# A change to a kernel

A Trainium2 kernel in raw Bass. Each change is traced through the code before it is run; then its result is given, and at the end why.

## The inputs

From the reference program:

~~~python
D_MODEL = 1024
BATCH = 1
SEQ = 512
DEPTH = 1
DEC_BATCH = 8
DEC_SEQ = 4
PAST_LEN = 4096
PAGE_SIZE = 128
RWKV_HEADS = 8
RWKV_HEAD_DIM = 64
RWKV_WIDTH = RWKV_HEADS * RWKV_HEAD_DIM
LORA_W = 64
LORA_A = 64
LORA_V = 32
LORA_G = 128
RWKV_SPLITS = (RWKV_WIDTH, 2 * RWKV_WIDTH, 3 * RWKV_WIDTH, 3 * RWKV_WIDTH + LORA_W, 3 * RWKV_WIDTH + LORA_W + LORA_A)
RWKV_COLS = 3 * RWKV_WIDTH + LORA_W + LORA_A + LORA_G
GN_EPS = RWKV_HEAD_DIM * 1e-5
CONV_WIDTH = 31
CONV_CH = 512
CONV_BUF = CONV_WIDTH - 1
N_MEM = 256
MEM_HEADS = 4
MEM_HEAD_DIM = 128
MEM_WIDTH = MEM_HEADS * MEM_HEAD_DIM
N_BRANCH = 3
OFF_GLU = RWKV_COLS
OFF_Q = OFF_GLU + 2 * CONV_CH
OFF_GATE = OFF_Q + MEM_WIDTH
IN_COLS = OFF_GATE + N_BRANCH * D_MODEL
N_EXPERTS = 128
TOP_K = 8
D_EXPERT = 256
D_SHARED = 256
ROUTED_SCALE = 2.5
MOE_BLOCK = 64
LN_EPS = 1e-5
ALPHA = (2 * DEPTH) ** 0.25
BETA = (8 * DEPTH) ** -0.25
kernel_name = 'rwkv7_conformer_memattn_moe_deepnorm_step'
~~~

The reference program's inputs, by name, type and shape:

~~~text
x_prompt: float32 [1, 512, 1024]
x_sample: float32 [8, 4, 1024]
state_wkv: float32 [1, 8, 8, 64, 64]
state_shift: float32 [1, 8, 1024]
state_conv: float32 [1, 8, 30, 512]
cache_mem_k: float32 [1, 8, 256, 4, 128]
cache_mem_v: float32 [1, 8, 256, 4, 128]
mem_prompt: float32 [1, 256, 1024]
w_in: float32 [1, 1024, 6400]
w_in_vmix: float32 [0, 1024, 32]
mu_shift: float32 [1, 1792]
mu_vmix: float32 [0, 32]
w0: float32 [1, 512]
w_up: float32 [1, 64, 512]
a0: float32 [1, 512]
a_up: float32 [1, 64, 512]
v0: float32 [0, 512]
v_up: float32 [0, 32, 512]
g_up: float32 [1, 128, 512]
k_k: float32 [1, 512]
k_a: float32 [1, 512]
r_k: float32 [1, 8, 64]
lnx_g: float32 [1, 512]
lnx_b: float32 [1, 512]
w_o_a: float32 [1, 512, 1024]
conv_w: float32 [1, 31, 512]
conv_b: float32 [1, 512]
cn_g: float32 [1, 512]
cn_b: float32 [1, 512]
w_o_b: float32 [1, 512, 1024]
w_mem_kv: float32 [1, 1024, 1024]
w_o_c: float32 [1, 512, 1024]
w_out: float32 [1, 1024, 1024]
ln1_g: float32 [1, 1024]
ln1_b: float32 [1, 1024]
ln2_g: float32 [1, 1024]
ln2_b: float32 [1, 1024]
w_router: float32 [1, 1024, 128]
b_router: float32 [1, 128]
w_e1: float32 [1, 128, 1024, 256]
w_e3: float32 [1, 128, 1024, 256]
w_e2: float32 [1, 128, 256, 1024]
w_s1: float32 [1, 1024, 256]
w_s3: float32 [1, 1024, 256]
w_s2: float32 [1, 256, 1024]
~~~

## The kernel

This version passes the check below. Parts that the changes do not touch are left out, as marked.

~~~python
from contextlib import ExitStack
import concourse.bass as bass
from concourse import mybir
F32 = mybir.dt.float32
U32 = mybir.dt.uint32
I32 = mybir.dt.int32
ALU = mybir.AluOpType
ACT = mybir.ActivationFunctionType
AX = mybir.AxisListType
ds = bass.ds
P = 128
D = 1024
KD = D // P
SEQ, BS, TS = 512, 8, 4
SB = TS + 1
NS = BS * SB
NT = SEQ + NS
HALF = NT // 2
W = 512
KW = W // P
HD = 64
CH = 64
NCH = SEQ // CH
TAPS = 31
BUF = TAPS - 1
NM = 256
MT = NM // P
MH = 4
RW = 3 * W + 64 + 64 + 128
N_RW, N_GLU, N_Q = RW // P, 2 * W // P, W // P
OFF_GLU, OFF_Q = RW, RW + 2 * W
OFF_GATE = OFF_Q + W
NE, TOPK, DE = 128, 8, 256
ALPHA = 2.0 ** 0.25
LN_EPS = 1e-5
GN_EPS = HD * 1e-5
RATE = 0.6065306597126334
ROUTED = 2.5
SLOTS = 64
FAR = 8192.0
TILES = [(i * P, P) for i in range(SEQ // P)] + [(SEQ, NS)]
NTT = len(TILES)
T_GLU, T_RW = 0, N_GLU
T_R, T_K, T_V, T_WA, T_G = T_RW, T_RW + KW, T_RW + 2 * KW, T_RW + 3 * KW, T_RW + 3 * KW + 1
T_Q = T_RW + N_RW
N_PROJ = T_Q + N_Q
PW = NT + 1
V_MU, V_W0, V_A0, V_KK, V_KA, V_RK, V_LG, V_LB, V_CB, V_CG, V_CBB = 0, 14, 18, 22, 26, 30, 34, 38, 42, 46, 50
N_VEC = 54
ARENA = 51976
WEXP = 6 * 1024
O_XT = 0
O_PROJ = O_XT + KD * NT
O_RATE = O_PROJ + N_PROJ * PW
O_AGATE = O_RATE + KW * NT
O_OUTG = O_AGATE + KW * NT
O_KKEY = O_OUTG + KW * NT
O_BKEY = O_KKEY + KW * NT
O_EXT = O_BKEY + KW * NT
O_EXS = O_EXT + KW * (SEQ + BUF)
O_CONV = O_EXS + KW * BS * (TS + BUF)
O_WBUF = O_CONV + KW * NT
O_TMP = O_WBUF + 2 * D
O_TOP = 38400
O_SPREAD = O_TOP + 2 * WEXP - P
assert O_TMP + KW + NT <= O_TOP
OUT_LOAD = 3
OUT_PROJECT = OUT_LOAD + 1 + BS + 2 * MT
OUT_WKV = OUT_PROJECT + 1
OUT_ALL = OUT_WKV + NTT
class Memory:
    def __init__(self, nc, ctx):
        self.nc, self.ctx, self.sems = nc, ctx, {}
        self.arena = self.sb("arena", [P, ARENA])
# ... lines 75 to 89 left out
        self.ps = [ctx.enter_context(nc.psum_tensor(f"bank{i}", [P, 512], F32)) for i in range(8)]
    def sb(self, name, shape, dt=F32):
        return self.ctx.enter_context(self.nc.sbuf_tensor(name, shape, dt))
    def sem(self, name):
        if name not in self.sems:
            self.sems[name] = self.nc.alloc_semaphore(name=name)
        return self.sems[name]
    def recycle(self, names):
        with self.nc.Block() as block:
            @block.gpsimd
            def _(pool):
                for name in names:
                    pool.sem_clear(self.sems[name])
        for name in names:
            self.nc.release_semaphore(self.sems.pop(name))
    def at(self, offset, *shape):
        n = 1
        for s in shape:
            n *= s
        assert offset + n <= ARENA
        v = self.arena[:, offset:offset + n]
        if len(shape) == 2:
            return v.rearrange("p (a b) -> p a b", a=shape[0])
        if len(shape) == 3:
            return v.rearrange("p (a b c) -> p a b c", a=shape[0], b=shape[1])
        if len(shape) == 4:
            return v.rearrange("p (a b c d) -> p a b c d", a=shape[0], b=shape[1], c=shape[2])
        return v
def sample_cols(ap):
    return ap.rearrange("p (b s) -> p b s", s=SB)[:, :, 1:SB]
def stage_load(nc, m, io):
# ... lines 121 to 125 left out
    exs = m.at(O_EXS, KW, BS, TS + BUF)
    ext = m.at(O_EXT, KW, SEQ + BUF)
    proj = m.at(O_PROJ, N_PROJ, PW)
    CR = BS * BUF // 2
# ... lines 130 to 144 left out
    with nc.Block() as block:
        @block.sync
        def _(sp):
            for i in range(NTT - 1):
                sp.dma_start(xtok[:, i, :], io["x_prompt"][0, i * P:(i + 1) * P, :]).then_inc(s_x[i], 16)
            sp.dma_start(xtok[0:NS:SB, NTT - 1, :], io["state_shift"][0]).then_inc(s_x[-1], 16)
            for t in range(TS):
                sp.dma_start(xtok[1 + t:NS:SB, NTT - 1, :], io["x_sample"][:, t, :]).then_inc(s_x[-1], 16)
            for u in range(2):
                sp.dma_start(m.at(O_WBUF, 2, KD, P)[:, u], io["w_in"][0].rearrange("(k p) n -> p k n", p=P)[:, :, OFF_GLU + u * P:OFF_GLU + (u + 1) * P])\
                  .then_inc(m.sem(f"w_in_loaded_{u}"), 16)
        @block.scalar
        def _(act):
            for at, name in ((V_MU, "mu_shift"), (V_W0, "w0"), (V_A0, "a0"), (V_KK, "k_k"), (V_KA, "k_a"),
                             (V_LG, "lnx_g"), (V_LB, "lnx_b"), (V_CB, "conv_b"), (V_CG, "cn_g"), (V_CBB, "cn_b")):
                v = io[name][0].rearrange("(j p) -> j p", p=P)
                act.dma_start(vrows[at:at + v.shape[0], :], v).then_inc(s_v, 16)
            act.dma_start(vrows[V_RK:V_RK + KW, :], io["r_k"][0].rearrange("(j h) n -> j (h n)", h=2)).then_inc(s_v, 16)
            act.dma_start(trows[0:TAPS * KW, :], io["conv_w"][0].rearrange("k (j p) -> (k j) p", p=P)).then_inc(s_v, 16)
            cs = io["state_conv"][0].rearrange("b i c -> (b i) c")
            for r in range(2):
                act.dma_start(crows[0:CR, r, :], cs[r * CR:(r + 1) * CR, :]).then_inc(s_cs, 16)
            act.dma_start(io["out_shift_p"][0], io["x_prompt"][:, SEQ - 1, :]).then_inc(m.sem("outputs_written"), 16)
            act.dma_start(io["out_shift_s"][0], io["x_sample"][:, TS - 1, :]).then_inc(m.sem("outputs_written"), 16)
            act.dma_start(io["out_conv_s"][0][:, 0:BUF - TS, :], io["state_conv"][0][:, TS:BUF, :])\
               .then_inc(m.sem("outputs_written"), 16)
        @block.gpsimd
        def _(pool):
# ... lines 173 to 222 left out
        def _(pe):
            pe.wait_ge(m.sem("identity_ready"), 1)
            for g, (sem, val, n, sources, _) in enumerate(groups):
                pe.wait_ge(sem, val)
                if g >= 8:
                    pe.wait_ge(s_e, g - 7)
                for k, src in enumerate(sources):
                    last = pe.transpose(m.ps[g % 8][:, k * n:(k + 1) * n] if src.shape[1] == P else None,
                                        src, m.ident[0:n, 0:n])
                last.then_inc(s_t, 1)
        @block.vector
        def _(dve):
            for g, (_, _, n, sources, out) in enumerate(groups):
                dve.wait_ge(s_t, g + 1)
                src = m.ps[g % 8][:, 0:n * len(sources)]
                if len(out.shape) == 3:
                    src = src.rearrange("p (k n) -> p k n", n=n)
                if len(out.shape) == 4:
                    src = src.rearrange("p (k b i) -> p k b i", k=KW, b=BS // 2)
                    for j in range(KW):
                        last = dve.tensor_copy(out[:, j], src[:, j])
                    last.then_inc(s_e, 1)
                    continue
                dve.tensor_copy(out, src).then_inc(s_e, 1)
            dve.wait_ge(s_e, len(groups))
            dve.memset(proj[:, :, 0:1], 0.0)
def stage_project(nc, m, io):
    xT, proj = m.at(O_XT, KD, NT), m.at(O_PROJ, N_PROJ, PW)
    ext, exs = m.at(O_EXT, KW, SEQ + BUF), m.at(O_EXS, KW, BS, TS + BUF)
    conv, wbuf, tmp = m.at(O_CONV, KW, NT), m.at(O_WBUF, 2, KD, P), m.at(O_TMP, NT)
    last_rows = m.at(O_TOP, 2, W)
    new_glu = m.at(O_TOP + 2 * W, KW, BS * TS)
    o = O_RATE
    memrow, memT = m.at(o, MT, D), m.at(o + MT * D, KD, NM)
    wkv = [m.at(o + 2 * MT * D + u * 4 * W, 4, W) for u in range(2)]
    kvrow = m.at(o + 2 * MT * D + 8 * W, MT, 2 * W)
    assert 3 * MT * D + 8 * W <= O_EXT - O_RATE
    w_in = io["w_in"][0].rearrange("(k p) n -> p k n", p=P)
    s_w = [m.sem(f"w_in_loaded_{u}") for u in range(2)]
# ... lines 262 to 264 left out
    with nc.Block() as block:
        @block.sync
        def _(sp):
            w_wa, w_g = m.at(O_LORA, W), m.at(O_LORA + W, W)
            sp.dma_start(w_wa[0:64, :], io["w_up"][0]).then_inc(m.sem("lora_weights"), 16)
            sp.dma_start(w_wa[64:128, :], io["a_up"][0]).then_inc(m.sem("lora_weights"), 16)
            sp.dma_start(w_g, io["g_up"][0]).then_inc(m.sem("lora_weights"), 16)
            for t0, tn, col in ((2, N_GLU - 2, OFF_GLU + 2 * P), (T_RW, N_RW, 0), (T_Q, N_Q, OFF_Q)):
                with sp.Fori(0, tn // 2) as i:
                    for u in range(2):
                        sp.wait_ge(s_mm, 2 * i + t0 + u - 1)
                        sp.dma_start(wbuf[:, u], w_in[:, :, ds((2 * i + u) * P + col, P)]).then_inc(s_w[u], 16)
            for t in range(MT):
                sp.dma_start(memrow[:, t, :], io["mem_prompt"][0, t * P:(t + 1) * P, :]).then_inc(m.sem("mem_loaded"), 16)
            w = io["w_mem_kv"][0].rearrange("(k p) n -> p k n", p=P)
            for n in range(4):
                if n >= 2:
                    sp.wait_ge(m.sem("mem_weights_used"), n - 1)
                sp.dma_start(wkv[n % 2], w[:, 4 * (n % 2):4 * (n % 2) + 4, (n // 2) * W:(n // 2 + 1) * W])\
                  .then_inc(m.sem(f"mem_weights_{n % 2}"), 16)
            sp.wait_ge(s_gc, 1)
            sp.dma_start(io["out_conv_p"][0, 0], last_rows[0:BUF, 0, :]).then_inc(m.sem("outputs_written"), 16)
            for b in range(BS):
                sp.dma_start(io["out_conv_s"][0, b, BUF - TS:BUF, :], last_rows[b * TS:(b + 1) * TS, 1, :])\
                  .then_inc(m.sem("outputs_written"), 16)
            sp.wait_ge(m.sem("mem_rows_copied"), 4)
            for t in range(MT):
                for x, name in enumerate(("out_mk", "out_mv")):
                    sp.dma_start(io[name][0, 0, t * P:(t + 1) * P].rearrange("m h d -> m (h d)"),
                                 kvrow[:, t, x * W:(x + 1) * W]).then_inc(m.sem("outputs_written"), 16)
            sp.wait_ge(m.sem("outputs_written"), 16 * OUT_PROJECT)
        @block.tensor
        def _(pe):
            with pe.Fori(0, N_PROJ // 2) as i:
                for u in range(2):
                    pe.wait_ge(s_w[u], 16 * i + 16)
                    pe.wait_ge(s_free, 2 * i + u + 1)
                    for k in range(KD):
                        for h in range(2):
                            mm = pe.matmul(m.ps[2 * u + h][:, 0:HALF], wbuf[:, u, k, :],
                                           xT[:, k, h * HALF:(h + 1) * HALF], start=(k == 0), stop=(k == KD - 1))
                    mm.then_inc(s_mm, 1)
            pe.wait_ge(s_glu, 1)
            for j in range(KW):
                pe.transpose(m.ps[4][0:BUF, j * P:(j + 1) * P], ext[:, j, SEQ:SEQ + BUF], m.ident[:, :])
            for j in range(KW):
                last = pe.transpose(m.ps[5][0:BS * TS, j * P:(j + 1) * P], new_glu[:, j, :], m.ident[:, :])
            last.then_inc(s_gt, 1)
            pe.wait_ge(m.sem("mem_loaded"), 32)
            pe.wait_ge(s_ev, N_PROJ)
            for g in range(4):
                for k in range(4):
                    c = 4 * (g % 2) + k
                    mm = pe.transpose(m.ps[g][:, k * P:(k + 1) * P], memrow[:, g // 2, c * P:(c + 1) * P], m.ident[:, :])
                mm.then_inc(m.sem("mem_turned"), 1)
            pe.wait_ge(m.sem("memT_ready"), 4)
            pe.wait_ge(s_gc, 1)
            for n in range(4):
                pe.wait_ge(m.sem(f"mem_weights_{n % 2}"), 16 * (n // 2 + 1))
                for t in range(MT):
                    for k in range(4):
                        mm = pe.matmul(m.ps[4 + 2 * (n // 2) + t][:, :], memT[:, 4 * (n % 2) + k, t * P:(t + 1) * P],
                                       wkv[n % 2][:, k, :], start=(n % 2 == 0 and k == 0), stop=(n % 2 == 1 and k == 3))
                mm.then_inc(m.sem("mem_weights_used"), 1)
        @block.scalar
        def _(act):
            act.sem_inc(s_free, 2)
            def copy_tiles(first, count, func):
                with act.Fori(0, count // 2) as i:
                    for u in range(2):
                        act.wait_ge(s_mm, 2 * i + first + u + 1)
                        act.activation(proj[:, ds(2 * i + first + u, 1), 1:1 + HALF], m.ps[2 * u][:, 0:HALF], func)
                        act.activation(proj[:, ds(2 * i + first + u, 1), 1 + HALF:PW], m.ps[2 * u + 1][:, 0:HALF], func)\
                           .then_inc(s_ev, 1)
                        act.wait_ge(s_ev, 2 * i + first + u + 1)
                        act.sem_inc(s_free, 1)
            copy_tiles(T_GLU, KW, ACT.Copy)
            copy_tiles(T_GLU + KW, KW, ACT.Sigmoid)
            copy_tiles(T_RW, N_RW + N_Q, ACT.Copy)
            act.wait_ge(s_gt, 1)
            act.activation(last_rows[0:BUF, 0, :], m.ps[4][0:BUF, :], ACT.Copy)
            act.activation(last_rows[0:BS * TS, 1, :], m.ps[5][0:BS * TS, :], ACT.Copy).then_inc(s_gc, 1)
            for g in range(4):
                act.wait_ge(m.sem("mem_turned"), g + 1)
                act.activation(memT[:, 4 * (g % 2):4 * (g % 2) + 4, (g // 2) * P:(g // 2 + 1) * P],
                               m.ps[g][:, :].rearrange("p (k n) -> p k n", k=4), ACT.Copy).then_inc(m.sem("memT_ready"), 1)
            for half in range(2):
                act.wait_ge(m.sem("mem_weights_used"), 2 * half + 2)
                for t in range(MT):
                    act.activation(kvrow[:, t, half * W:(half + 1) * W], m.ps[4 + 2 * half + t][:, :], ACT.Copy)\
                       .then_inc(m.sem("mem_rows_copied"), 1)
# ... lines 356 to 392 left out
O_UP = O_PROJ
O_DOWN = O_PROJ + KW * SEQ
O_BEFORE = O_EXT
SVALS = 6 * HD
O_SV = (O_PROJ + T_WA * PW, O_CONV - 2 * SVALS)
O_SVH = O_SV[0] + 2 * SVALS
O_SY = O_SV[1] - TS * HD // 2
O_SSTATE = O_WBUF + 1024
O_STMP = O_TOP + 2 * WEXP
O_MASKS = O_TOP + 3072
O_STATE = O_WBUF
O_PT = O_TOP + 5120
O_LORA = O_PT + KW * NT + KW * NS
O_PROWS = O_LORA + 2 * W + SEQ
assert O_PROWS + 6 * W <= O_SPREAD
assert O_SY >= O_EXT + KW * NT and O_SSTATE + HD * HD // 2 <= O_TOP
assert O_SVH + (TS + 1) * HD // 2 <= O_PROJ + (T_G + 1) * PW
def stage_prepare(nc, m, io):
    proj = m.at(O_PROJ, N_PROJ, PW)
# ... lines 412 to 414 left out
    up, down, before = m.at(O_UP, KW, SEQ), m.at(O_DOWN, KW, SEQ), m.at(O_BEFORE, KW, NT)
    cum, squares, factor = before, m.at(O_PT, KW, NT), m.at(O_PROWS, KW, NT)
    w_wa, w_g, restart = m.at(O_LORA, W), m.at(O_LORA + W, W), m.at(O_LORA + 2 * W, SEQ)
    one_ka, norm, decay_s = m.at(O_TMP, KW), m.at(O_TMP + KW, NT), m.at(O_PT + KW * NT, KW, NS)
    rows, spread = m.at(O_PROWS, 6, W), m.at(O_SPREAD, P)
    state, masks = m.at(O_STATE, KW, HD), m.at(O_MASKS, 5, HD)
    qri = [m.at(O_TOP + u * 768, KW, 3, HD) for u in range(2)]
    sem = m.sem
    s_lora, s_lc = sem("lora_product"), sem("lora_copied")
# ... lines 424 to 428 left out
        def _(sp):
            for q in range(6):
                sp.wait_ge(sem("sample_rows_copied"), q + 1)
                sp.dma_start(io["sample_vectors"][:, :, q, :].rearrange("h r i -> r h i"),
                             rows[0:NS, q, :].rearrange("r (h i) -> r h i", i=HD)).then_inc(sem("sample_vectors_out"), 16)
        @block.gpsimd
        def _(pool):
            pool.memset(restart, 1.0)
            pool.drain()
            pool.memset(restart[:, 0:SEQ:CH], 0.0).then_inc(sem("restart_ready"), 1)
            pool.drain()
            pool.memset(state, 0.0)
            for u in range(2):
                pool.tensor_copy(qri[u][:, :, 2, :], m.fold[:, :].rearrange("p (o c) -> p o c", o=1).to_broadcast([P, KW, HD]))
            for h in range(2):
                r = slice(h * HD, (h + 1) * HD)
                pool.drain()
                pool.tensor_copy(masks[r, 0, :], m.lower[r, r])
                pool.drain()
                pool.tensor_copy(masks[r, 1:3, :], m.upper[r, :, r])
            pool.drain()
            pool.memset(masks[:, 3:5, :], 1.0)
# ... lines 451 to 502 left out
        def _(act):
            act.activation(proj[0:64, T_WA, 1:PW], proj[0:64, T_WA, 1:PW], ACT.Tanh).then_inc(sem("rate_inputs"), 1)
            for j in range(KW):
                for x, (out, vec) in enumerate(((rate, V_W0), (agate, V_A0))):
                    g = 2 * j + x
                    act.wait_ge(s_lora, g + 1)
                    for h, (a, b) in enumerate(halves):
                        last = act.activation(out[:, j, a:b], m.ps[2 * (g % 4) + h][:, 0:HALF], ACT.Sigmoid,
                                              bias=m.vec[:, vec + j:vec + j + 1])
                    last.then_inc(s_lc, 1)
                if j == 0:
                    act.activation(proj[:, T_G, 1:PW], proj[:, T_G, 1:PW], ACT.Sigmoid).then_inc(sem("outgate_inputs"), 1)
            act.wait_ge(sem("key_sums_read"), 1)
            act.activation(norm, norm, ACT.Sqrt).then_inc(sem("key_roots"), 1)
            for j in range(KW):
                act.wait_ge(s_g, j + 1)
                for h, (a, b) in enumerate(halves):
                    last = act.activation(outg[:, j, a:b], m.ps[2 + 2 * (j % 3) + h][:, 0:HALF], ACT.Copy)
                last.then_inc(s_gc, 1)
            act.wait_ge(sem("rates_cumulated"), 4)
            act.activation(up, cum[:, :, 0:SEQ], ACT.Exp, scale=RATE)
            act.activation(down, cum[:, :, 0:SEQ], ACT.Exp, scale=-RATE)
            act.activation(decay_s, rate[:, :, SEQ:NT], ACT.Exp, scale=-RATE).then_inc(sem("sample_decay"), 1)
            act.wait_ge(sem("rates_before"), 1)
            act.drain()
            act.activation(before[:, :, 0:SEQ], squares[:, :, 0:SEQ], ACT.Exp, scale=-RATE)
            for q in range(6):
                act.wait_ge(sem("sample_rows"), q + 1)
                act.activation(rows[0:NS, q, :], m.ps[q][0:NS, :], ACT.Copy).then_inc(sem("sample_rows_copied"), 1)
        @block.vector
        def _(dve):
            for j in range(KW):
                dve.tensor_scalar(kkey[:, j, :], key[:, j, :], m.vec[:, V_KK + j:V_KK + j + 1], None, ALU.mult)
            dve.tensor_scalar(one_ka, m.vec[:, V_KA:V_KA + KW], -1.0, 1.0, ALU.mult, ALU.add)
            dve.drain()
            dve.tensor_tensor(squares, kkey, kkey, ALU.mult).then_inc(sem("key_squares"), 1)
            dve.wait_ge(sem("restart_ready"), 1)
            for j in range(KW):
                dve.wait_ge(s_lc, 2 * j + 1)
                dve.tensor_tensor_scan(cum[:, j, 0:SEQ], restart, rate[:, j, 0:SEQ], 0.0, ALU.mult, ALU.add)\
                   .then_inc(sem("rates_cumulated"), 1)
                dve.wait_ge(s_lc, 2 * j + 2)
                dve.tensor_scalar(factor[:, j, :], agate[:, j, :], m.vec[:, V_KA + j:V_KA + j + 1], one_ka[:, j:j + 1],
                                  ALU.mult, ALU.add)
                if j == 1:
                    dve.wait_ge(sem("key_sums"), 1)
                    for h, (a, b) in enumerate(halves):
                        last = dve.tensor_scalar(norm[:, a:b], m.ps[h][:, 0:HALF], 1e-24, None, ALU.max)
                    last.then_inc(sem("key_sums_read"), 1)
                dve.drain()
                dve.tensor_tensor(key[:, j, :], key[:, j, :], factor[:, j, :], ALU.mult)
            dve.wait_ge(sem("key_roots"), 1)
            dve.reciprocal(norm, norm).then_inc(sem("key_norms"), 1)
            dve.wait_ge(sem("key_sums"), 1)
            dve.tensor_tensor(squares[:, :, 0:SEQ], cum[:, :, 0:SEQ], rate[:, :, 0:SEQ], ALU.subtract)\
               .then_inc(sem("rates_before"), 1)
            for j in range(KW):
                dve.wait_ge(s_back, j + 1)
                for h, (a, b) in enumerate(halves):
                    last = dve.tensor_tensor(kkey[:, j, a:b], m.ps[(4, 6, 0, 2)[j] + h][:, 0:HALF], kkey[:, j, a:b], ALU.mult)
                last.then_inc(s_kk, 1)
            dve.drain()
            dve.tensor_tensor(factor, rec, key, ALU.mult)
            dve.drain()
            for j in range(KW):
                last = dve.tensor_scalar(factor[:, j, :], factor[:, j, :], m.vec[:, V_RK + j:V_RK + j + 1], None, ALU.mult)
            last.then_inc(sem("bonus_terms"), 1)
            dve.tensor_tensor(bkey, kkey, agate, ALU.mult).then_inc(sem("sample_keys"), 1)
            dve.drain()
            for j in range(KW):
                dve.wait_ge(s_bonus, j + 1)
                for h, (a, b) in enumerate(halves):
                    last = dve.tensor_tensor(agate[:, j, a:b], m.ps[2 * j + h][:, 0:HALF], val[:, j, a:b], ALU.mult)
                last.then_inc(s_bc, 1)
def wkv_programs(m, io):
    proj = m.at(O_PROJ, N_PROJ, PW)
    rec, key, val = (proj[:, t:t + KW, 1:PW] for t in (T_R, T_K, T_V))
    yout = rec
    kkey, bkey = m.at(O_KKEY, KW, NT), m.at(O_BKEY, KW, NT)
    up, down, before = m.at(O_UP, KW, SEQ), m.at(O_DOWN, KW, SEQ), m.at(O_BEFORE, KW, NT)
    o = O_TOP
    qri, o = [m.at(o + u * 768, KW, 3, HD) for u in range(2)], o + 1536
    bvec, o = [m.at(o + u * 256, KW, HD) for u in range(2)], o + 512
    kvec, o = [m.at(o + u * 256, KW, HD) for u in range(2)], o + 512
    vvec, o = [m.at(o + u * 256, KW, HD) for u in range(2)], o + 512
    assert o == O_MASKS
    masks, o = m.at(o, 5, HD), o + 5 * HD
    xs, o = m.at(o, KW, 4, HD), o + 1024
    ys, o = m.at(o, KW, 4, HD), o + 1024
    grown, o = [m.at(o + u * 768, KW, 3, HD) for u in range(2)], o + 1536
    rhs, o = m.at(o, KW, HD), o + 256
    sa, o = m.at(o, KW, HD), o + 256
    assert o <= O_PROWS
    state, sdec = m.at(O_STATE, KW, HD), m.at(O_WBUF + 256, KW, HD)
    sout, o = m.at(o, KW, P), o + KW * P
    assert o <= O_TOP + 8192
    LEVELS = 6
    heads = [slice(h * HD, (h + 1) * HD) for h in range(2)]
    sem = m.sem
    s_bd, s_v = sem("chunk_vectors"), sem("chunk_values")
    s_gram, s_ma, s_mb = sem("gram"), sem("gram_masked"), sem("key_gram_masked")
    s_sq, s_na, s_r = sem("squared"), sem("squared_copied"), sem("inverse_grown")
    s_u, s_un, s_sa, s_sac = sem("rhs_done"), sem("rhs_copied"), sem("sa_done"), sem("sa_copied")
    s_y, s_yc, s_st, s_sd = sem("y_done"), sem("y_copied"), sem("state_product"), sem("state_done")
    def a(p):
        return m.ps[p]
    def b(p):
        return m.ps[KW + p]
    def level_bank(p, lv):
        return (a, b)[lv % 2](p)
    def chunks(eng, body):
        with eng.Fori(0, NCH // 2 - 1) as i:
            for u in range(2):
                body(2 * i + u, u, True)
        body(NCH - 2, 0, True)
        body(NCH - 1, 1, False)
    R32 = HD // 2
    sv2 = [m.at(x, 2, 6, HD) for x in O_SV]
    vh, ssa = m.at(O_SVH, TS, R32), m.at(O_SVH + TS * R32, R32)
    sy, st, stmp = m.at(O_SY, TS, R32), m.at(O_SSTATE, R32, HD), m.at(O_STMP, 8, HD)
    def sync(sp):
        sp.wait_ge(sem("sample_vectors_out"), 96)
        vectors = io["sample_vectors"].rearrange("h (b s) q i -> (h b) (s q i)", s=SB)
        for v in range(2):
            for x in range(2):
                sp.dma_start(sv2[x][64 * v:64 * v + 64].rearrange("p t q i -> p (t q i)"),
                             vectors[:, (1 + 2 * x) * SVALS:(3 + 2 * x) * SVALS]).then_inc(sem("sample_in"), 16)
            for h in range(8):
                sp.dma_start(st[64 * v + 8 * h:64 * v + 8 * h + 8].rearrange("p a b -> p (a b)"),
                             io["state_wkv"][0, :, h, v * R32:(v + 1) * R32, :].rearrange("b v k -> b (v k)"))\
                  .then_inc(sem("sample_in"), 16)
    def gpsimd(pool):
        pool.memset(yout[:, :, SEQ:NT], 0.0)
        def row_sums(out):
            n = HD // 2
            while n > 1:
                pool.tensor_tensor(stmp[:, :, 0:n], stmp[:, :, 0:n], stmp[:, :, n:2 * n], ALU.add)
                pool.drain()
                n //= 2
            pool.tensor_tensor(out, stmp[:, :, 0], stmp[:, :, 1], ALU.add)
        def sample_step(t):
            sv = sv2[t // 2]
            def bk(q_):
                return sv[:, t % 2, q_:q_ + 1, :].to_broadcast([P, 8, HD])
            for g in range(4):
                rows = slice(8 * g, 8 * g + 8)
                s = st[:, rows, :]
                def bv(x):
                    return x.rearrange("p (v o) -> p v o", o=1).to_broadcast([P, 8, HD])
                pool.tensor_tensor(stmp[:], s, bk(4), ALU.mult)
                pool.drain()
                pool.tensor_tensor(s, s, bk(1), ALU.mult)
                row_sums(ssa[:, rows])
                pool.drain()
                pool.tensor_tensor(stmp[:], bk(5), bv(ssa[:, rows]), ALU.mult)
                pool.drain()
                pool.tensor_tensor(s, s, stmp[:], ALU.subtract)
                pool.drain()
                pool.tensor_tensor(stmp[:], bk(2), bv(vh[:, t, rows]), ALU.mult)
                pool.drain()
                pool.tensor_tensor(s, s, stmp[:], ALU.add)
                pool.drain()
                pool.tensor_tensor(stmp[:], s, bk(0), ALU.mult)
                pool.drain()
                row_sums(sy[:, t, rows])
                pool.drain()
        pool.wait_ge(sem("sample_in"), 16 * 20)
        for v in range(2):
            pool.drain()
            for t in range(TS):
                pool.tensor_copy(vh[64 * v:64 * v + 64, t], sv2[t // 2][64 * v:64 * v + 64, t % 2, 3, v * R32:(v + 1) * R32])
        pool.drain()
        for t in range(TS):
            sample_step(t)
        pool.drain()
        pool.sem_inc(sem("sample_steps_done"), 1)
    def tensor(pe):
        def product(out, w, x, **flags):
            for r in heads:
                mm = pe.matmul(out[r], w[r], x[r], **flags)
            return mm
        def chunk(n, u):
            pe.wait_ge(s_bd, n + 1)
            pe.wait_ge(s_v, n + 1)
            for p in range(KW):
                moving = qri[u][:, p].rearrange("p q t -> p (q t)")
                pe.wait_ge(s_sd, 4 * n + p + 1)
                product(a(p)[:, 0:64], qri[u][:, p, 0, :], bvec[u][:, p, :], start=True, stop=True)
                product(a(p)[:, 64:256], bvec[u][:, p, :], moving, start=True, stop=True)
                pe.wait_ge(s_yc, 4 * n + p + 1)
                product(b(p)[:, 0:192], kvec[u][:, p, :], moving, start=True, stop=True)
                product(b(p)[:, 192:256], vvec[u][:, p, :], m.fold[:, :], start=True, stop=True).then_inc(s_gram, 1)
            for lv in range(LEVELS):
                for p in range(KW):
                    out, g = level_bank(p, lv), grown[lv % 2][:, p]
                    if lv == 0:
                        pe.wait_ge(s_ma, 4 * n + p + 1)
                        product(out[:, 64:128], xs[:, p, 0, :], xs[:, p, 1, :], start=True, stop=True)
                        product(out[:, 128:192], xs[:, p, 1, :], xs[:, p, 0, :], start=True, stop=True).then_inc(s_sq, 1)
                        continue
                    if lv == 1:
                        pe.wait_ge(s_mb, 4 * n + p + 1)
                        pe.wait_ge(s_na, 20 * n + p + 1)
                    else:
                        pe.wait_ge(s_r, 20 * n + KW * (lv - 2) + p + 1)
                    cols = 128 if lv < LEVELS - 2 else 64
                    last = product(out[:, 0:cols], g[:, 2, :], g[:, 0:2].rearrange("p q t -> p (q t)")[:, 0:cols],
                                   start=True, stop=True)
                    if lv < LEVELS - 1:
                        last = product(out[:, 128:192], g[:, 1, :], g[:, 2, :], start=True, stop=True)
                    last.then_inc(s_sq, 1)
            for p in range(KW):
                product(a(p)[:, 0:64], qri[u][:, p, 0, :], state[:, p, :], start=True, stop=False)
                product(a(p)[:, 0:64], ys[:, p, 0, :], ys[:, p, 3, :], start=False, stop=True).then_inc(s_u, 1)
            for p in range(KW):
                pe.wait_ge(s_r, 20 * n + KW * (LEVELS - 2) + p + 1)
                pe.wait_ge(s_un, 4 * n + p + 1)
                product(a(p)[:, 64:128], grown[LEVELS % 2][:, p, 0, :], rhs[:, p, :], start=True, stop=True).then_inc(s_sa, 1)
                product(b(p)[:, 0:64], state[:, p, :], qri[u][:, p, 1, :], start=True, stop=False)
                product(b(p)[:, 0:64], ys[:, p, 3, :], ys[:, p, 1, :], start=False, stop=False)
            for p in range(KW):
                pe.wait_ge(s_sac, 4 * n + p + 1)
                product(a(p)[:, 128:192], xs[:, p, 3, :], sa[:, p, :], start=True, stop=False)
                product(a(p)[:, 128:192], ys[:, p, 2, :], ys[:, p, 3, :], start=False, stop=True).then_inc(s_st, 1)
                product(b(p)[:, 0:64], sa[:, p, :], xs[:, p, 2, :], start=False, stop=True).then_inc(s_y, 1)
        for n in range(NCH):
            chunk(n, n % 2)
        pe.wait_ge(s_sd, 4 * NCH + 4)
        pe.wait_ge(s_yc, 4 * NCH + 1)
        for p in range(KW):
            last = pe.transpose(m.ps[KW][0:HD, p * P:(p + 1) * P], state[:, p, :], m.ident[:, :])
        last.then_inc(sem("state_turned"), 1)
    def scalar(act):
        def values(n, u):
            act.activation(vvec[u], val[:, :, ds(n * CH, CH)], ACT.Copy).then_inc(s_v, 1)
        def chunk(n, u, more):
            if more:
                values(n + 1, 1 - u)
            for lv in range(LEVELS - 1):
                for p in range(KW):
                    act.wait_ge(s_sq, 24 * n + KW * lv + p + 1)
                    first = 1 if lv < LEVELS - 2 else 2
                    act.activation(grown[(lv + 1) % 2][:, p, first:3].rearrange("p q t -> p (q t)"),
                                   level_bank(p, lv)[:, first * HD:3 * HD], ACT.Copy).then_inc(s_na, 1)
            for p in range(KW):
                act.wait_ge(s_u, 4 * n + p + 1)
                act.activation(rhs[:, p, :], a(p)[:, 0:64], ACT.Copy, scale=-1.0).then_inc(s_un, 1)
            for p in range(KW):
                act.wait_ge(s_sa, 4 * n + p + 1)
                act.activation(sa[:, p, :], a(p)[:, 64:128], ACT.Copy).then_inc(s_sac, 1)
            for p in range(KW):
                act.wait_ge(s_y, 4 * n + p + 1)
                act.activation(yout[:, p, ds(n * CH, CH)], b(p)[:, 0:64], ACT.Copy).then_inc(s_yc, 1)
        act.sem_inc(s_yc, 4)
        values(0, 0)
        chunks(act, chunk)
        act.wait_ge(sem("state_turned"), 1)
        act.activation(sout[0:HD].rearrange("p a b -> p (a b)"), m.ps[KW][0:HD, :], ACT.Copy).then_inc(sem("state_rows"), 1)
        act.wait_ge(sem("state_rows"), 1)
        act.dma_start(io["out_wkv_p"][0, 0].rearrange("h v k -> v h k"),
                      sout[0:HD].rearrange("p a (b k) -> p (a b) k", k=HD)).then_inc(sem("outputs_written"), 16)
        act.wait_ge(sem("outputs_written"), 16 * OUT_WKV)
    def vector(dve):
        def vectors(n, u):
            cols = ds(n * CH, CH)
            dve.tensor_tensor(qri[u][:, :, 0, :], kkey[:, :, cols], before[:, :, cols], ALU.mult)
            dve.tensor_tensor(bvec[u], bkey[:, :, cols], up[:, :, cols], ALU.mult)
            dve.tensor_tensor(qri[u][:, :, 1, :], rec[:, :, cols], down[:, :, cols], ALU.mult)
            dve.tensor_tensor(kvec[u], key[:, :, cols], up[:, :, cols], ALU.mult).then_inc(s_bd, 1)
        def chunk(n, u, more):
            for p in range(KW):
                dve.wait_ge(s_gram, 4 * n + p + 1)
                dve.tensor_tensor(xs[:, p], a(p)[:, 0:256].rearrange("p (q t) -> p q t", q=4), masks[:, 0:4], ALU.mult)\
                   .then_inc(s_ma, 1)
                dve.drain()
                dve.tensor_tensor(grown[1][:, p, 0, :], m.fold[:, :], xs[:, p, 1, :], ALU.subtract)
                dve.tensor_tensor(ys[:, p], b(p)[:, 0:256].rearrange("p (q t) -> p q t", q=4), masks[:, 1:5], ALU.mult)\
                   .then_inc(s_mb, 1)
            if more:
                vectors(n + 1, 1 - u)
            for lv in range(1, LEVELS):
                for p in range(KW):
                    if lv < LEVELS - 1:
                        dve.wait_ge(s_na, 20 * n + KW * lv + p + 1)
                    else:
                        dve.wait_ge(s_sq, 24 * n + KW * lv + p + 1)
                    dve.tensor_tensor(grown[(lv + 1) % 2][:, p, 0, :], level_bank(p, lv)[:, 0:64],
                                      grown[lv % 2][:, p, 0, :], ALU.add).then_inc(s_r, 1)
            for p in range(KW):
                dve.tensor_scalar(sdec[:, p, :], state[:, p, :], down[:, p, ds(n * CH + CH - 1, 1)], None, ALU.mult)
            dve.drain()
            for p in range(KW):
                dve.wait_ge(s_st, 4 * n + p + 1)
                dve.wait_ge(s_sa, 4 * n + p + 1)
                dve.scalar_tensor_tensor(out=state[:, p, :], in0=a(p)[:, 128:192],
                                         scalar=down[:, p, ds(n * CH + CH - 1, 1)],
                                         in1=sdec[:, p, :], op0=ALU.mult, op1=ALU.add).then_inc(s_sd, 1)
        dve.sem_inc(s_sd, 4)
        vectors(0, 0)
        chunks(dve, chunk)
    return sync, gpsimd, tensor, scalar, vector
WKV_ONLY = ("chunk_vectors", "chunk_values", "gram", "gram_masked", "key_gram_masked", "sample_steps_done", "squared", "squared_copied",
            "inverse_grown", "rhs_done", "rhs_copied", "sa_done", "sa_copied", "y_done", "y_copied", "state_product", "state_done", "state_turned", "state_rows", "lora_product", "lora_copied", "outgate_product", "outgate_copied", "norms_spread", "keys_normed", "bonus_sums",
            "bonus_done", "rate_inputs", "outgate_inputs", "key_sums_read", "key_roots", "restart_ready", "sample_keys",
            "key_squares", "key_sums", "key_norms", "rates_before", "rates_cumulated", "sample_decay", "sample_rows",
            "sample_rows_copied", "bonus_terms")
O_ATT = O_RATE
def attend_programs(m, io):
    proj = m.at(O_PROJ, N_PROJ, PW)
    q = proj[:, T_Q:T_Q + MH, 1:PW]
    yv = proj[:, T_R:T_R + KW, 1:PW]
    att = m.at(O_ATT, MH, NT)
    vcache = m.at(O_TOP, BS, MT, W)
    kcache = [m.at(O_TOP + 8192 + u * 1024, MT, W) for u in range(2)]
    kcT = [m.at(O_TOP + 10240 + u * 1024, MH, NM) for u in range(2)]
    kvrow = m.at(O_PROJ + T_K * PW, MT, 2 * W)
    assert T_K * PW + MT * D <= T_Q * PW
    o = O_KKEY
    kT, o = m.at(o, MH, NM), o + 1024
    probs, o = m.at(o, 4, NM), o + 1024
    probsT, o = m.at(o, MT, SEQ), o + 1024
    srows, o = m.at(o, BS, P), o + 1024
    assert o <= O_BKEY + KW * NT
    sy, st = m.at(O_SY, TS, HD // 2), m.at(O_SSTATE, HD // 2, HD)
    syrow = m.at(O_EXT, W)
    stats = m.at(O_EXT + KW * NT, 24)
    smax, sneg, ssum, sinv = (m.at(O_EXT + W + x * BS, BS) for x in range(4))
    sprob = m.at(O_PROJ, BS, NM)
    sprobT = m.at(O_PROJ + BS * NM, BS, MT, P)
    assert 2 * BS * NM <= 2 * KW * PW
    WIN = 32
    assert O_EXT + KW * NT + 24 <= O_SY
    SCALE = float(P) ** -0.5
    sem = m.sem
    R32 = HD // 2
    def sync(sp):
        kc = io["cache_mem_k"][0].rearrange("b (t p) h d -> b p t (h d)", p=P)
        vc = io["cache_mem_v"][0].rearrange("b (t p) h d -> b p t (h d)", p=P)
        for b in range(2):
            sp.dma_start(kcache[b], kc[b]).then_inc(sem(f"key_cache_{b}"), 16)
        sp.wait_ge(sem("chunk_vectors"), NCH)
        for t in range(MT):
            for x, name in enumerate(("out_mk", "out_mv")):
                sp.dma_start(kvrow[:, t, x * W:(x + 1) * W],
                             io[name][0, 0, t * P:(t + 1) * P].rearrange("m h d -> m (h d)")).then_inc(sem("mem_rows_loaded"), 16)
        sp.wait_ge(sem("state_done"), 4 * NCH + 4)
        sp.wait_ge(sem("y_copied"), 4 * NCH + 4)
        for b in range(BS):
            sp.dma_start(vcache[:, b], vc[b]).then_inc(sem("value_cache"), 16)
            if b + 2 < BS:
                sp.wait_ge(sem("key_cache_turned"), b + 1)
                sp.dma_start(kcache[b % 2], kc[b + 2]).then_inc(sem(f"key_cache_{b % 2}"), 16)
# ... lines 855 to 875 left out
        pe.wait_ge(sem("state_rows"), 1)
# ... lines 877 to 974 left out
            last.then_inc(sem("scores_read"), 1)
            sample_exp(2 * h)
            key_cacheT(2 * h + 1)
            act.wait_ge(sem("probs_turned"), h + 1)
            for t in range(MT):
                act.activation(probsT[:, t, :], m.ps[4 + t][:, :], ACT.Copy).then_inc(sem("probsT_ready"), 1)
            act.wait_ge(sem("att_done"), h + 1)
            act.activation(att[:, h, 0:SEQ], m.ps[6][:, :], ACT.Copy).then_inc(sem("att_copied"), 1)
            sample_exp(2 * h + 1)
        for g in range(2):
            act.wait_ge(sem("sprob_turned"), g + 1)
            act.activation(sprobT[:, 2 * g:2 * g + 2].rearrange("p b t n -> p (b t n)"), m.ps[2 + g][:, :], ACT.Copy)\
               .then_inc(sem("sprobT_ready"), 1)
        for g in range(2):
            act.wait_ge(sem("sample_att"), g + 1)
            act.activation(srows[:, 4 * g:4 * g + 4, :].rearrange("p b d -> p (b d)"), m.ps[g][:, :], ACT.Copy)\
               .then_inc(sem("sample_att_copied"), 1)
        act.wait_ge(sem("att_zeroed"), 1)
        for g in range(2):
            act.wait_ge(sem("sample_att_turned"), g + 1)
            at = SEQ + 4 * SB * g
            for h in range(MH):
                act.activation(sample_cols(att[:, h, at:at + 4 * SB]),
                               m.ps[6 + g][:, :].rearrange("p (b c) -> p b c", b=4)[:, :, (h + 1) * WIN - TS:(h + 1) * WIN],
                               ACT.Copy)
    def vector(dve):
        def softmax_head(h):
            dve.wait_ge(sem("scores_done"), h + 1)
            for g in range(2):
                dve.tensor_reduce(stats[:, 4 + 2 * g:6 + 2 * g], m.ps[2 + g][:, :].rearrange("p (k n) -> p k n", k=2),
                                  AX.X, ALU.max)
            dve.drain()
            if h >= 1:
                dve.wait_ge(sem("probs_turned"), h)
            dve.tensor_scalar(stats[:, 0:4], stats[:, 4:8], -SCALE, None, ALU.mult).then_inc(sem("maxima"), 1)
        def normalise_head(h):
            dve.wait_ge(sem("scores_read"), h + 1)
            dve.reciprocal(stats[:, 12:16], stats[:, 8:12])
            dve.drain()
            for i in range(4):
                last = dve.tensor_scalar(probs[:, i, :], probs[:, i, :], stats[:, 12 + i:13 + i], None, ALU.mult)
            last.then_inc(sem("probs_ready"), 1)
        def sample_max(b):
            dve.wait_ge(sem("sample_scores"), b + 1)
            dve.tensor_reduce(smax[:, b:b + 1], m.ps[7][:, (b % 2) * NM:(b % 2 + 1) * NM], AX.X, ALU.max)
            dve.drain()
            dve.tensor_scalar(sneg[:, b:b + 1], smax[:, b:b + 1], -SCALE, None, ALU.mult).then_inc(sem("sample_maxima"), 1)
        def sample_normalise(b):
            dve.wait_ge(sem("sprob_raw"), b + 1)
            dve.reciprocal(sinv[:, b:b + 1], ssum[:, b:b + 1])
            dve.drain()
            dve.tensor_scalar(sprob[:, b, :], sprob[:, b, :], sinv[:, b:b + 1], None, ALU.mult).then_inc(sem("sprob_ready"), 1)
        dve.memset(att[:, :, SEQ:NT], 0.0).then_inc(sem("att_zeroed"), 1)
        for h in range(MH):
            softmax_head(h)
            if h >= 1:
                sample_normalise(2 * h - 1)
            sample_max(2 * h)
            normalise_head(h)
            sample_normalise(2 * h)
            sample_max(2 * h + 1)
        sample_normalise(BS - 1)
        for g in range(2, 4):
            dve.wait_ge(sem("sprob_turned"), g + 1)
            dve.tensor_copy(sprobT[:, 2 * g:2 * g + 2].rearrange("p b t n -> p (b t n)"), m.ps[2 + g][:, :])\
               .then_inc(sem("sprobT_ready"), 1)
        dve.wait_ge(sem("sample_y_turned"), 1)
        for j in range(KW):
            dve.tensor_copy(sample_cols(yv[:, j, SEQ:NT]),
                                   m.ps[0][:, j * 32:(j + 1) * 32].rearrange("p (b t) -> p b t", b=BS))
    return sync, tensor, scalar, vector
def stage_wkv_attend(nc, m, io):
    wkv_sync, wkv_gpsimd, wkv_tensor, wkv_scalar, wkv_vector = wkv_programs(m, io)
    att_sync, att_tensor, att_scalar, att_vector = attend_programs(m, io)
    with nc.Block() as block:
        @block.sync
        def _(sp):
            wkv_sync(sp)
            att_sync(sp)
        @block.gpsimd
        def _(pool):
            wkv_gpsimd(pool)
        @block.tensor
        def _(pe):
            wkv_tensor(pe)
            att_tensor(pe)
        @block.scalar
        def _(act):
            wkv_scalar(act)
            att_scalar(act)
        @block.vector
        def _(dve):
            wkv_vector(dve)
            att_vector(dve)
O_GW = O_PROJ + T_K * PW
O_OW = O_GW + 2 * D
O_GATE = O_OW + 2 * W
O_GTMP = O_GATE + 2 * NT
assert O_GTMP + NT <= O_PROJ + (T_Q + N_Q) * PW
O_MERGED = O_KKEY
assert O_MERGED + KD * NT <= O_EXT
def load_w13(sp, m, io, e, buf, sem):
    w = m.at(O_WEXP[buf], 3, 2 * D)
    for x, name in enumerate(("w_e1", "w_e3")):
        src = io[name][0][ds(e, 1)].rearrange("e (p c) n -> p (e c n)", c=KD)
        sp.dma_start(w[:, x, :], src).then_inc(sem, 16)
def load_w2(sp, m, io, e, buf, sem):
    w = m.at(O_WEXP[buf], 3, 2 * D)
    src = io["w_e2"][0][ds(e, 1)].rearrange("e (p c) n -> p (e c n)", c=2)
    sp.dma_start(w[:, 2, :], src).then_inc(sem, 16)
def prefetch_expert(sp, m, io, e):
    load_w13(sp, m, io, e, e, m.sem(f"expert_w13_{e // 2}"))
    load_w2(sp, m, io, e, e, m.sem(f"expert_w2_{e // 2}"))
def stage_merge(nc, m, io):
    xT, proj = m.at(O_XT, KD, NT), m.at(O_PROJ, N_PROJ, PW)
    yv, conv = proj[:, T_R:T_R + KW, 1:PW], m.at(O_CONV, KW, NT)
    bonus, outg = m.at(O_AGATE, KW, NT), m.at(O_OUTG, KW, NT)
    order = ((2, "w_o_c", m.at(O_ATT, KW, NT)), (1, "w_o_b", conv), (0, "w_o_a", yv))
    gw = [m.at(O_GW + u * D, KD, P) for u in range(2)]
    ow = [m.at(O_OW + u * W, KW, P) for u in range(2)]
    gate, gtmp = m.at(O_GATE, 2, NT), m.at(O_GTMP, NT)
    merged = m.at(O_MERGED, KD, NT)
    ysq = m.at(O_EXT, KW, NT)
    csq, means = m.at(O_PROJ, KW, NT), m.at(O_PROJ + KW * NT, KW, NT)
    cdev = means[:, 0, :]
    wout, ws = m.at(O_WOUT, KD, D), [m.at(o, KD, DE) for o in O_WS]
    w_in = io["w_in"][0].rearrange("(k p) n -> p k n", p=P)
    sem = m.sem
    s_g, s_o = sem("gate_product"), sem("branch_product")
    s_sig, s_free, s_m = sem("gates_ready"), sem("merge_banks_free"), sem("branch_merged")
    s_ns, s_nr = sem("norm_sums"), sem("norm_sums_read")
    I = KD // 2
    with nc.Block() as block:
        @block.sync
        def _(sp):
            def load(x, u, tile):
                b, name, _ = order[x]
                w_o = io[name][0].rearrange("(k p) n -> p k n", p=P)
                sp.dma_start(gw[u], w_in[:, :, ds(tile * P + OFF_GATE + b * D, P)]).then_inc(sem(f"branch_weights_{u}"), 16)
                sp.dma_start(ow[u], w_o[:, :, ds(tile * P, P)]).then_inc(sem(f"branch_weights_{u}"), 16)
            for x in range(3):
                if x == 0:
                    load(0, 0, 0)
                    load(0, 1, 1)
                if x == 1:
                    w = io["w_out"][0].rearrange("(k p) n -> p k n", p=P)
                    for k in range(0, KD, 4):
                        sp.dma_start(wout[:, k:k + 4, :], w[:, k:k + 4, :]).then_inc(sem("w_out_loaded"), 16)
                if x == 2:
                    for y, name in enumerate(("w_s1", "w_s3")):
                        sp.dma_start(ws[y], io[name][0].rearrange("(k p) n -> p k n", p=P)).then_inc(sem("shared_loaded"), 16)
                with sp.Fori(1 if x == 0 else 0, I) as i:
                    for u in range(2):
                        sp.wait_ge(s_o, 8 * x + 2 * i + u - 1)
                        load(x, u, 2 * i + u)
        @block.tensor
        def _(pe):
            def step(x, i, u):
                pe.wait_ge(sem(f"branch_weights_{u}"), 32 * I * x + 32 * i + 32)
                pe.wait_ge(s_free, 8 * x + 2 * i + u + 1)
                for k in range(KD):
                    for h in range(2):
                        mm = pe.matmul(m.ps[4 * u + h][:, 0:HALF], gw[u][:, k, :], xT[:, k, h * HALF:(h + 1) * HALF],
                                       start=(k == 0), stop=(k == KD - 1))
                mm.then_inc(s_g, 1)
                for k in range(KW):
                    for h in range(2):
                        mm = pe.matmul(m.ps[4 * u + 2 + h][:, 0:HALF], ow[u][:, k, :],
                                       order[x][2][:, k, h * HALF:(h + 1) * HALF], start=(k == 0), stop=(k == KW - 1))
                mm.then_inc(s_o, 1)
            def head_sums(src):
                for j in range(KW):
                    for h in range(2):
                        mm = pe.matmul(m.ps[2 * j + h][:, 0:HALF], m.heads[:, :], src[:, j, h * HALF:(h + 1) * HALF],
                                       start=True, stop=True)
                mm.then_inc(s_ns, 1)
            def channel_sums(src):
                for h in range(2):
                    for j in range(KW):
                        mm = pe.matmul(m.ps[h][:, 0:HALF], m.ones[:, :], src[:, j, h * HALF:(h + 1) * HALF],
                                       start=(j == 0), stop=(j == KW - 1))
                mm.then_inc(s_ns, 1)
# ... lines 1157 to 1275 left out
O_WOUT = O_TOP
O_XROWS = O_PROJ + 8 * D
O_LNZ = O_XROWS + 2 * D
O_WS = (O_LNZ + 2 * D, O_RATE)
assert O_GTMP + NT <= O_WS[0] and O_WS[0] + KD * DE <= O_RATE
O_JUNK = O_RATE + KD * DE
O_WR = O_JUNK + D
O_BR = O_WR + D
O_MSTAT = O_BR + NE
O_SCORE = O_MSTAT + 64
O_WEXP = (O_TOP, O_TOP + WEXP, 0, WEXP)
AHEAD = 2
NEP = NE + 2 * AHEAD
O_PLACE = O_SCORE + NTT * NE
O_HT = O_MERGED + KD * NT
O_INFO = O_HT + KD * NT
O_LN = O_INFO + NTT * NEP * 3
assert O_PLACE + NTT * NEP <= O_MERGED and O_LN + 2 * D <= O_TOP
O_SACT = O_MERGED
O_SSAM = O_SACT + 2 * NT
O_ROUTE = O_SACT + 4 * NT
assert O_ROUTE + 3 * NTT * NE + 8 * NTT + 32 <= O_HT
O_OH = O_TOP + 2 * WEXP
O_GATES = O_OH + 2 * NTT * P
assert O_GATES + 4 <= ARENA
O_XG = 2 * WEXP
O_XTE = O_XG + 2 * D
assert O_XTE + 2 * KD * P <= O_WS[0]
O_YG = O_HT
O_HE = O_YG + 2 * D
O_SE = O_HE + DE
O_HTE = O_SE + DE
assert O_HTE + DE <= O_INFO
O_RES = O_XTE + 2 * KD * P
O_W2S = O_RES + NTT * D
assert O_W2S + 2 * D <= O_PLACE
ABSENT = 4096.0
MAX_ROUNDS = (BS * TS + SEQ + SLOTS - 1) // SLOTS
NP = NE // 2
SHARED_BANKS = ((7, 3), (1, 2), (7, 3), (1, 2))
SHARED_GROUPS = ((0, 0), (1, 0), (0, 1), (1, 1))
def stage_mix_experts(nc, m, io):
# ... lines 1318 to 1334 left out
    sem = m.sem
# ... lines 1336 to 1350 left out
    S = SLOTS
# ... lines 1352 to 1717 left out
O_PART = (0, TOPK * D, O_TOP, O_SSAM + 2 * BS * TS, 0)
O_CSTAT = O_PLACE
assert 2 * TOPK * D <= O_RES and O_PART[3] + TOPK * D <= O_LN and O_CSTAT + 8 * NTT <= O_SACT and O_TOP + TOPK * D + D <= ARENA
RES_ROWS = [P] * (NTT - 1) + [BS * TS]
def stage_combine(nc, m, io):
    part, z = [m.at(o, TOPK, D) for o in O_PART], m.at(O_RES, NTT, D)
    lnp, stats = m.at(O_LN, 2, D), m.at(O_CSTAT, NTT, 8)
    ssam = m.at(O_SSAM, 2, BS * TS)
    sact, w2s, junk = m.at(O_SACT, 2, NT), m.at(O_W2S, 2, D), m.at(O_TOP + TOPK * D, D)
    sem = m.sem
    s_low, s_high, s_sum, s_sq, s_var, s_dev, s_y = (
        sem(f"final_{x}") for x in ("low_ranks", "high_ranks", "sum", "squares", "variance", "deviation", "rows"))
    def bank(i, h):
        return m.ps[2 * (i % 4) + h]
    with nc.Block() as block:
        @block.sync
        def _(sp):
            routed = io["routed_rows"].rearrange("(t k) d -> t k d", k=TOPK)
            for i, (c0, n) in enumerate(TILES[:-1]):
                for x in range(2):
                    sp.dma_start(part[i][:, 4 * x:4 * x + 4, :], routed[c0:c0 + n, 4 * x:4 * x + 4, :])\
                      .then_inc(sem(f"parts_{x}_loaded_{i}"), 16)
            sp.wait_ge(s_low, 1)
            sp.wait_ge(s_high, 1)
            for x in range(2):
                for t in range(TS):
                    sp.dma_start(part[-1][t:BS * TS:TS, 4 * x:4 * x + 4, :], routed[SEQ + 1 + t:NT:SB, 4 * x:4 * x + 4, :])\
                      .then_inc(sem(f"parts_{x}_loaded_{NTT - 1}"), 16)
            for i, (c0, n) in enumerate(TILES):
                sp.wait_ge(s_y, i + 1)
                if i < NTT - 1:
                    sp.dma_start(io["out_y_p"][0, c0:c0 + n, :], z[:, i, :]).then_inc(sem("outputs_written"), 16)
                else:
                    sp.dma_start(io["out_y_s"].rearrange("b t d -> (b t) d"), z[0:BS * TS, i, :]).then_inc(sem("outputs_written"), 16)
            sp.wait_ge(sem("outputs_written"), 16 * OUT_ALL)
        @block.tensor
        def _(pe):
            pe.wait_ge(sem("shared_down_loaded"), 16)
            for i, n in enumerate(RES_ROWS):
                if i >= 4:
                    pe.wait_ge(s_sum, i - 3)
                for h in range(2):
                    cols = slice(h * 512, (h + 1) * 512)
                    for j in range(2):
                        rows = sact[:, j, i * P:(i + 1) * P] if i < NTT - 1 else ssam[:, j, :]
                        pe.matmul(bank(i, h)[0:n, :], rows, w2s[:, j, cols], start=(j == 0), stop=False)
                pe.wait_ge(sem(f"parts_0_loaded_{i}"), 16 if i < NTT - 1 else 16 * TS)
                for k in range(4):
                    for h in range(2):
                        cols = slice(h * 512, (h + 1) * 512)
                        mm = pe.matmul(bank(i, h)[0:n, :], m.ident[0:n, 0:n], part[i][0:n, k, cols], start=False, stop=(k == 3))
                mm.then_inc(s_low, 1)
        @block.scalar
        def _(act):
            for i, n in enumerate(RES_ROWS):
                zi, st = z[0:n, i, :], stats[0:n, i, :]
                act.wait_ge(s_sum, i + 1)
                act.activation(junk[0:n, :], zi, ACT.Square, bias=st[:, 1:2], accum_out=st[:, 2:3]).then_inc(s_sq, 1)
                act.wait_ge(s_sq, i + 1)
                act.activation(st[:, 4:5], st[:, 2:3], ACT.Sqrt, scale=1.0 / D, bias=m.eps[0:n, 1:2]).then_inc(s_dev, 1)
                act.wait_ge(s_var, i + 1)
                act.activation(zi, zi, ACT.Identity, scale=st[:, 5:6], bias=st[:, 6:7]).then_inc(sem("final_normed"), 1)
# ... lines 1780 to 1822 left out
STAGES = (stage_load, stage_project, stage_prepare, stage_wkv_attend, stage_merge, stage_mix_experts,
          stage_combine)
SHAPES = {
# ... lines 1826 to 1835 left out
OUTPUTS = [
# ... lines 1837 to 1840 left out
def build(nc):
    io = {n: nc.dram_tensor(f"in_{n}", s, F32, kind="ExternalInput").ap() for n, s in SHAPES.items()}
    io |= {n: nc.dram_tensor(n, s, F32, kind="ExternalOutput").ap() for n, s in OUTPUTS}
    io["sample_vectors"] = nc.dram_tensor("sample_vectors", (8, NS, 6, HD), F32, kind="Internal").ap()
    io["sample_y"] = nc.dram_tensor("sample_y", (2, 8, BS, TS, HD // 2), F32, kind="Internal").ap()
    io["h_rows"] = nc.dram_tensor("h_rows", (NT, D), F32, kind="Internal").ap()
    io["routed_rows"] = nc.dram_tensor("routed_rows", (NT * TOPK, D), F32, kind="Internal").ap()
# ... lines 1848 to 1863 left out
~~~

## The check

Each version is built for the chip and then run in the instruction-level simulator with its race detector on. The run must end, and the outputs must be finite and agree with the reference within bounds. A version can fail by a data race, a semaphore race, a deadlock, NaN or inf, wrong values, a read of memory that it has not written, or a refusal by the build. The simulator fills memory that was never written with NaN and refuses most reads of bytes that still belong to an earlier tile.

## Change 1, to the kernel above

~~~diff
--- before.py
+++ after.py
@@ -594,8 +594,8 @@
     sa, o = m.at(o, KW, HD), o + 256
     assert o <= O_PROWS
     state, sdec = m.at(O_STATE, KW, HD), m.at(O_WBUF + 256, KW, HD)
-    sout, o = m.at(o, KW, P), o + KW * P
-    assert o <= O_TOP + 8192
+    sout = m.at(O_TMP, KW, P)
+    assert O_TMP + KW * P <= O_TOP
     LEVELS = 6
     heads = [slice(h * HD, (h + 1) * HD) for h in range(2)]
     sem = m.sem
@@ -761,7 +761,6 @@
         act.wait_ge(sem("state_rows"), 1)
         act.dma_start(io["out_wkv_p"][0, 0].rearrange("h v k -> v h k"),
                       sout[0:HD].rearrange("p a (b k) -> p (a b) k", k=HD)).then_inc(sem("outputs_written"), 16)
-        act.wait_ge(sem("outputs_written"), 16 * OUT_WKV)
     def vector(dve):
         def vectors(n, u):
             cols = ds(n * CH, CH)
@@ -1062,6 +1061,7 @@
         def _(act):
             wkv_scalar(act)
             att_scalar(act)
+            act.wait_ge(m.sem("outputs_written"), 16 * OUT_WKV)
         @block.vector
         def _(dve):
             wkv_vector(dve)
~~~

### Trace

1. The diff, in order.
   - Hunk 1: `sout` moves from the running `o` to `m.at(O_TMP, KW, P)`. The assert becomes `O_TMP + KW * P <= O_TOP`.
   - Hunk 2: `act.wait_ge(sem("outputs_written"), 16 * OUT_WKV)` leaves the end of the wkv scalar program.
   - Hunk 3: the same wait is added after `att_scalar(act)`.

2. Offsets, in fp32 columns. NS = 8*5 = 40, NT = 552, PW = 553, N_PROJ = 8+14+4 = 26.
   - O_PROJ = 4416 and O_RATE = 4416 + 14378 = 18794.
   - Five blocks of 2208 give O_EXT = 29834.
   - O_EXS = 29834 + 2168 = 32002, O_CONV = 33090, O_WBUF = 35298, O_TMP = 35298 + 2048 = 37346.
   - The new `sout` covers 37346..37858. The assert holds: 37858 <= 38400. The build accepts the placement, with the same shape, dtype and memory as before.

3. Question: is 37346..37858 still in use by the previous stage? `norm` sits at O_TMP + 4 and `one_ka` at O_TMP, both in stage_prepare. `stage_wkv_attend` opens its own `nc.Block()`, and no access to either name is printed in the wkv programs. `state` is 35298..35554 and `sdec` is 35554..35810, both below. No clash comes from these names.

4. Question: what else lives there within this block? `st = m.at(O_SSTATE, R32, HD)` with O_SSTATE = O_WBUF + 1024 = 36322 and size 32*64 = 2048, so `st` covers 36322..38370. The new `sout` lies wholly inside. Relative to `st` it is elements 1024..1535, which are rows 16..23 of `st[:, rows, :]`. The assert in the diff compares only with O_TOP and does not see `st`.

5. Accesses to `st`.
   - `sp.dma_start(st[64 * v + 8 * h:...]...)` fills all 128 partitions, counted by `sample_in`, 20 DMAs: 2*(2+8), value 320.
   - Pool waits `pool.wait_ge(sem("sample_in"), 16 * 20)` and runs four steps. In each, group g = 2 has `rows = slice(16, 24)`, and writes `s` by `pool.tensor_tensor(s, s, bk(1), ALU.mult)`, then a subtract and an add. t = 0, t = 1 and t = 3 all touch exactly columns 37346..37858.
   - Then `pool.sem_inc(sem("sample_steps_done"), 1)`.

6. Access to `sout`: ACT writes `sout[0:HD]`, partitions 0..63, all 512 columns, after `act.wait_ge(sem("state_turned"), 1)`. Its DMA then reads the same bytes after `state_rows`.
   Question: does anything order ACT's write against Pool's steps? `state_turned` comes from PE after `pe.wait_ge(s_sd, 4 * NCH + 4)` = 36 and `pe.wait_ge(s_yc, 4 * NCH + 1)` = 33. `state_done` is raised by DVE and `y_copied` by ACT. DVE's chunks wait on `gram`, `squared`, `squared_copied`, `state_product` and `sa_done`, all from PE or ACT. PE's chunks wait on DVE and ACT counts. At n = 0, n = 4 and n = 7 none of those waits names a Pool count. `sample_steps_done` is not waited on in the wkv tensor, scalar or vector programs, and it is raised only after the last sample step.

7. In the other direction, Pool waits only on `sample_in` and never on ACT. The Trainium skill's architecture page says the engines run in parallel, each with its own stream, and meet only through semaphores. So ACT's write of partitions 0..63 is unordered with Pool's read-modify-writes of rows 16..23, and `sout`'s DMA read is unordered with them too. A lucky schedule does not add an edge. If Pool were still running, its state would be overwritten with the prompt state. If it had finished, the final sample states there could be lost. The lines that send `st` out are left out, but the Pool conflict needs none of them.

8. Question: does the old location explain the removed wait? Old `sout` began at O_TOP + 7488 and ended at O_TOP + 8000. That lies inside `vcache` b = 7 (O_TOP + 7168..8192), loaded after `key_cache_turned` reaches 6. Moving `sout` takes it out of `vcache`, so dropping the early wait is harmless to the value cache.

9. The moved wait: OUT_PROJECT = 3+1+8+4 = 16, so stage_project's sync wait establishes 256. The wkv DMA adds 16, giving 272 = 16*17 = 16 * OUT_WKV. OUT_ALL = 17 + 5, and those five are stage_combine's outputs. The count is reachable and ends the block with the DMA landed. No hang follows, and `state_rows` is still waited before the DMA.

10. Weighing. The build and the semaphore counts hold. The overlap of `sout` with `st` rows 16..23 on partitions 0..63 has no ordering edge, so a detector reports it before outputs are compared. Wrong sample states are the secondary effect. The forecast is a data race between ACT's `sout` write and Pool's accesses to `st`.

Verdict before the run: it fails with a data race (chance of passing: 3 in 100).

### Result

The version failed with a data race.

~~~text
RaceCondition: Single-core race (core 0)
WRITE(arena) without proper synchronization with prior op READ(arena) which is Pool instruction #191, but this WRITE is only synchronized with Pool instructions through #55.
Prior Instruction I-1488 :  PL TensorTensor out=[dt.float32@arena_set+50688:[[51976, 128], [1, 512]]] in=[dt.float32@arena_set+37346:[[51976, 128], [1, 512]], dt.float32@arena_set+15860:[[51976, 128], [0, 8], [1, 64]]] op=AluOpType.mult 
Current Instruction I-4479 : ACT Activation wait:S[state_turned]>=1 out=[dt.float32@arena_set+37346:[[51976, 64], [1, 512]]] in=[dt.float32@bank4_set:[[512, 64], [1, 512]], 0, 1, 0] func=ActivationFunctionType.Copy  update:S[state_rows]++1
~~~

## Trying a fix

Steps 4 to 7 found it. Pool #191 (I-1488) reads `st` rows 16..23 at 37346 into `stmp` at 50688; ACT's I-4479 writes `sout` at 37346, ordered only through Pool #55. A wait would still lose the final rows, so `sout` needs columns outside `st` and `vcache`.

~~~diff
--- before.py
+++ after.py
@@ -595,6 +595,6 @@
     assert o <= O_PROWS
     state, sdec = m.at(O_STATE, KW, HD), m.at(O_WBUF + 256, KW, HD)
-    sout = m.at(O_TMP, KW, P)
-    assert O_TMP + KW * P <= O_TOP
+    sout = m.at(O_STMP + 8 * HD, KW, P)
+    assert O_STMP + 8 * HD + KW * P <= ARENA
     LEVELS = 6
     heads = [slice(h * HD, (h + 1) * HD) for h in range(2)]
~~~

`stmp` ends at 51200, so `sout` takes 51200..51712, inside ARENA at 51976 and above `kcT`, which ends at 50688. No printed buffer of this block overlaps it. The moved wait still holds the block until the DMA lands, before `O_OH` reuses these columns. The risks are a likely small chance of a hidden user in the left-out attend lines, and an ordering that the early wait gave; neither appears in the printed code. Chance of passing: 91 in 100.

The patched version passed the check.

The run confirms that 51200..51712 conflicts with no access the simulator saw, and that the wait holds from its new place; a chip run was not made. The patch cures the fault: it adds no wait and keeps both the move and the moved wait. The claim "A wait would still lose the final rows" rests partly on left-out lines. No other printed place needs mending.

## Why change 1 failed

The rule comes from the message and the skill's architecture page: engines are ordered only through semaphores, so an overlap of two engines' buffers needs a chain of waits between them. In the passing kernel none was needed, because `sout` at 45888..46400 was disjoint from `st`. On a chip, the unordered write could lose or corrupt sample state or the prompt's output; that was not run.

The trace in hindsight. The forecast was right. Steps 4 to 6 decided it: `sout` inside `st`, then the chain behind `state_turned` followed to its end without a Pool count. The offsets, the 20 DMAs, the counts 36 and 33, and 272 = 16*17 all recount. The result settles the missing ACT-to-Pool ordering. The patched version keeps the moved wait and passes, which agrees with steps 8 and 9 in the simulator. The lines that store `st` are left out, as step 7 said, and the loss of final sample states was not shown by a run. Counted without the wait and the drains, Pool #191 is the 136th Pool instruction of this block, in step t = 1 and group g = 2, so #55 is the last one before the block.

To carry over. When a buffer moves to a hand-computed arena offset, compare its range with every view live in the same block, including views sized past the base the new assert names, and for each overlap look for a chain of waits that puts one side's last access before the other side's first, and check that no data still needed is overwritten.
